# A change to a kernel

A Trainium2 kernel in Tile for eight cores. Each change is traced through the code before it is run; then its result is given, and at the end why.

## The inputs

From the reference program:

~~~python
D_MODEL = 2048
BATCH = 1
SEQ = 512
DEPTH = 1
N_META = 16
BLOCK_Q = 128
SB_HEADS = 8
SB_HEAD_DIM = 128
SB_WIDTH = SB_HEADS * SB_HEAD_DIM
DIFF_HEADS = 8
DIFF_QK_DIM = 64
DIFF_V_DIM = 2 * DIFF_QK_DIM
DIFF_QK_WIDTH = DIFF_HEADS * 2 * DIFF_QK_DIM
DIFF_WIDTH = DIFF_HEADS * DIFF_V_DIM
MIX_WIDTH = SB_WIDTH + DIFF_WIDTH
IN_SIZES = (SB_WIDTH, SB_WIDTH, SB_WIDTH, SB_WIDTH,
            DIFF_QK_WIDTH, DIFF_QK_WIDTH, DIFF_WIDTH, DIFF_WIDTH)
IN_WIDTH = 4 * SB_WIDTH + 2 * DIFF_QK_WIDTH + 2 * DIFF_WIDTH
ROPE_THETA = 500000.0
ROT_DIM = DIFF_QK_DIM // 4
RMS_EPS = 1e-6
SUBLN_EPS = 1e-5
kernel_name = "hybrid_stickbreak_diffattn_layer"
_drawn_inputs = setup_float32
def setup_float32(seed: int = 0) -> dict:
    key = jax.random.key(0)
    ks = jax.random.split(key, 13)
    f32 = jnp.float32
    x = jax.random.normal(ks[0], (BATCH, SEQ, D_MODEL), f32)
    meta = jax.random.normal(ks[1], (N_META, D_MODEL), f32)
    norm_w = 1.0 + 0.02 * jax.random.normal(ks[2], (DEPTH, D_MODEL), f32)
    w_in = jax.random.normal(ks[3], (DEPTH, D_MODEL, IN_WIDTH), f32) * D_MODEL ** -0.5
    q_norm_w = 1.0 + 0.02 * jax.random.normal(ks[4], (DEPTH, DIFF_QK_DIM), f32)
    k_norm_w = 1.0 + 0.02 * jax.random.normal(ks[5], (DEPTH, DIFF_QK_DIM), f32)
    lambda_q1 = 0.1 * jax.random.normal(ks[6], (DEPTH, DIFF_QK_DIM), f32)
    lambda_k1 = 0.1 * jax.random.normal(ks[7], (DEPTH, DIFF_QK_DIM), f32)
    lambda_q2 = 0.1 * jax.random.normal(ks[8], (DEPTH, DIFF_QK_DIM), f32)
    lambda_k2 = 0.1 * jax.random.normal(ks[9], (DEPTH, DIFF_QK_DIM), f32)
    subln_w = 1.0 + 0.02 * jax.random.normal(ks[10], (DEPTH, DIFF_V_DIM), f32)
    w_out = jax.random.normal(ks[11], (DEPTH, MIX_WIDTH, D_MODEL), f32) * MIX_WIDTH ** -0.5
    return {"x": x, "meta": meta, "norm_w": norm_w, "w_in": w_in,
            "q_norm_w": q_norm_w, "k_norm_w": k_norm_w,
            "lambda_q1": lambda_q1, "lambda_k1": lambda_k1,
            "lambda_q2": lambda_q2, "lambda_k2": lambda_k2,
            "subln_w": subln_w, "w_out": w_out}
def setup_float32(seed=0):
    import zlib
    import numpy as np
    out = dict(_drawn_inputs(seed))
    spreads = {}
    factors = {'norm_w': 3.761,
     'q_norm_w': 8.0,
     'k_norm_w': 8.0,
     'lambda_q1': 6.971,
     'lambda_k2': 8.0,
     'subln_w': 22.897}
    for name, (base, spread) in spreads.items():
        noise = np.random.default_rng([zlib.crc32(name.encode()), seed]).standard_normal(out[name].shape)
        drawn = base * np.exp(spread * noise) if base else spread * noise
        out[name] = __import__('jax').numpy.asarray(drawn.astype(out[name].dtype))
    for name, factor in factors.items():
        out[name] = (out[name] * factor).astype(out[name].dtype)
    return out
def setup_inputs():
    return {k: jnp.asarray(v).astype(jnp.bfloat16) for k, v in setup_float32(0).items()}
~~~

## The kernel

This version passes the check below.

~~~python
import math
import ml_dtypes
import numpy as np
from concourse import mybir
import concourse.bass as bass
from concourse.libnrt import PhysicalAddress, logical_to_physical_core_id, get_dma_mask_from_physical
AF = mybir.ActivationFunctionType
ALU = mybir.AluOpType
AX = mybir.AxisListType
BF = mybir.dt.bfloat16
FH = mybir.dt.float16
F32 = mybir.dt.float32
def input_shard_spec():
    return {"w_out": (None, None, ("core_a", "core_b", "hbm"))}
def _consts():
    pos = np.arange(528, dtype=np.float64)
    inv = 500000.0 ** (-np.arange(0, 16, 2, dtype=np.float64) / 16)
    ang = pos[:, None] * inv[None, :]
    c, s = np.cos(ang), np.sin(ang)
    row = np.concatenate([c, c, -s, s], axis=1)
    tab = np.zeros((128, 5, 32), np.float32)
    for b in range(4):
        tab[:, b] = row[16 + 128 * b:16 + 128 * (b + 1)]
    tab[112:, 4] = row[:16]
    ident = np.eye(128, dtype=np.float32)
    q = np.arange(128)[:, None]
    k = np.arange(128)[None, :]
    m_sb = np.where(k < q, 0.0, -1e30).astype(np.float32)
    m_df = np.where(k <= q, 0.0, -1e30).astype(np.float32)
    sel = np.zeros((128, 128), np.float32)
    for p in range(128):
        sel[p, 112 + p // 8] = 1.0
    cst = np.concatenate([ident, sel, m_sb, m_df], axis=1)
    return tab.reshape(128, 160), cst.astype(ml_dtypes.bfloat16)
def kernel(tc, ins, outs):
    nc = tc.nc
    x, meta, w, wo, out = ins["x"], ins["meta"], ins["w_in"], ins["w_out"], outs[0]
    tab_np, cst_np = _consts()
    tab_d = nc.inline_tensor(tab_np)
    cst_d = nc.inline_tensor(cst_np)
    lam_init = 0.8 - 0.6 * math.exp(0.0)
    SEGS = [(4, 5), (0, 1), (2, 6), (3, 7)]
    with tc.sbuf_pool(name="sbuf", bufs=1) as pool, tc.sbuf_pool(name="work", bufs=2) as wk, \
            tc.psum_pool(name="pst", bufs=2) as pst, tc.psum_pool(name="psa", bufs=3) as psa, \
            tc.psum_pool(name="pss", bufs=1) as pss, tc.psum_pool(name="psm", bufs=1) as psm:
        pid = nc.sync.partition_id()
        xs = pool.tile([128, 4, 2048], BF, name="xs")
        wt = pool.tile([128, 16, 8, 128], BF, name="wt")
        mt = pool.tile([16, 2048], BF, name="mt")
        mt8 = pool.tile([128, 256], BF, name="mt8")
        cst = pool.tile([128, 512], BF, name="cst")
        ident, sel, m_sb, m_df = (cst[:, i * 128:(i + 1) * 128] for i in range(4))
        idh = pool.tile([128, 128], FH, name="idh")
        tab = pool.tile([128, 5, 2, 16], F32, name="tab")
        nwr = pool.tile([16, 128], BF, name="nwr")
        wq = pool.tile([128, 2, 64], BF, name="wq")
        lv = pool.tile([128, 4, 64], BF, name="lv")
        sub = pool.tile([128, 1], BF, name="sub")
        subc = pool.tile([128, 1], F32, name="subc")
        Ss = [pool.tile([128, 17 + 128 * (b + 1)], F32, name=f"S{b}") for b in range(4)]
        wot = pool.tile([128, 16, 256], BF, name="wot")
        xres = pool.tile([128, 4, 256], BF, name="xres")
        xv = x[0].rearrange("(b p) d -> p b d", p=128)
        wv = w[0].rearrange("(k p) (s c) -> p k s c", p=128, s=8)
        nc.scalar.dma_start(out=cst[:, 0:256], in_=cst_d[:, 0:256])
        nc.scalar.dma_start(out=nwr[:], in_=ins["norm_w"][0].rearrange("(k p) -> k p", p=128))
        nc.scalar.dma_start(out=mt[:], in_=meta[:, :])
        nc.scalar.dma_start(out=mt8[:], in_=meta.rearrange("t (c d) -> (t c) d", c=8))
        def load_w(p, k0, k1):
            for g in SEGS[p]:
                nc.sync.dma_start(out=wt[:, k0:k1, g, :], in_=wv[:, k0:k1, g, bass.ds(pid * 128, 128)])
        def load_x(dc):
            nc.sync.dma_start(out=xs[:, :, dc * 256:(dc + 1) * 256], in_=xv[:, :, dc * 256:(dc + 1) * 256])
        load_x(0)
        load_w(0, 0, 2)
        load_x(1)
        load_w(0, 2, 4)
        load_x(2)
        load_x(3)
        load_w(0, 4, 8)
        load_x(4)
        load_x(5)
        load_w(0, 8, 12)
        load_x(6)
        load_x(7)
        load_w(0, 12, 16)
        load_w(1, 0, 8)
        nc.sync.dma_start(out=wq[:, 0, :], in_=ins["q_norm_w"][0].partition_broadcast(128))
        nc.sync.dma_start(out=wq[:, 1, :], in_=ins["k_norm_w"][0].partition_broadcast(128))
        nc.sync.dma_start(out=tab[:].rearrange("p a b c -> p (a b c)"), in_=tab_d[:, :])
        load_w(1, 8, 12)
        load_w(1, 12, 16)
        nc.sync.dma_start(out=cst[:, 256:512], in_=cst_d[:, 256:512])
        load_w(2, 0, 8)
        for i, n in enumerate(["lambda_q1", "lambda_k1", "lambda_q2", "lambda_k2"]):
            nc.sync.dma_start(out=lv[:, i, :], in_=ins[n][0].partition_broadcast(128))
        nc.sync.dma_start(out=sub[:], in_=ins["subln_w"].rearrange("o p -> p o"))
        load_w(2, 8, 16)
        load_w(3, 0, 8)
        load_w(3, 8, 16)
        nc.sync.dma_start(out=xres[:], in_=xv[:, :, bass.ds(pid * 256, 256)])
        nc.sync.dma_start(out=wot[:], in_=wo[0].rearrange("(t p) c -> p t c", p=128))
        mhalf = pool.tile([128, 8], F32, name="mhalf")
        one = pool.tile([128, 1], F32, name="one")
        half = pool.tile([128, 1], F32, name="half")
        nwT = pool.tile([128, 16], F32, name="nwT")
        xTm = pool.tile([128, 16, 16], FH, name="xTm")
        mraw = pool.tile([128, 4, 128], FH, name="mraw")
        aws = [pool.tile([128, 240 + 128 * b + 16], BF, name=f"aw{b}") for b in range(4)]
        wws = [pool.tile([128, 240 + 128 * b + 16], BF, name=f"ww{b}") for b in range(4)]
        yall = [pool.tile([128, 8, 256], BF, name=f"yall{b}") for b in range(4)]
        xT = pool.tile([128, 16, 512], FH, name="xT")
        ssq = pool.tile([128, 4, 4], F32, name="ssq")
        qk = [pool.tile([128, 5, 128], FH, name=f"qk{b}") for b in range(5)]
        qkS = [pool.tile([128, 2, 128], FH, name=f"qkS{b}") for b in range(5)]
        qkD = [pool.tile([128, 3, 128], FH, name=f"qkD{b}") for b in range(5)]
        raw = [pool.tile([128, 256], FH, name=f"raw{b}") for b in range(5)]
        rw = [pool.tile([128, 256], FH, name=f"rw{b}") for b in range(5)]
        wqk = pool.tile([128, 4, 64], BF, name="wqk")
        m4 = pool.tile([128, 8], F32, name="m4")
        m4e = pool.tile([128, 8], F32, name="m4e")
        vv = [pool.tile([128, 2, 128], BF, name=f"vv{b}") for b in range(5)]
        gss = [pool.tile([128, 4], F32, name=f"gss{b}") for b in range(5)]
        gse = [pool.tile([128, 4], F32, name=f"gse{b}") for b in range(5)]
        rst = [pool.tile([128, 4], F32, name=f"rst{b}") for b in range(5)]
        rr = pool.tile([128, 8], F32, name="rr")
        ms = pool.tile([128, 8], F32, name="ms")
        mss = pool.tile([128, 1], F32, name="mss")
        mssb = pool.tile([128, 1], BF, name="mssb")
        msl = pool.tile([128, 1], BF, name="msl")
        sst = pool.tile([128, 4], F32, name="sst")
        hr = pool.tile([128, 4], F32, name="hr")
        ls = pool.tile([128, 2], F32, name="ls")
        le = pool.tile([128, 2], F32, name="le")
        nlam = pool.tile([128, 1], F32, name="nlam")
        mps = psm.tile([128, 2, 16], F32, name="mps")
        acc1 = [psa.tile([128, 2, 256], F32, name="acc") for _ in range(2)]
        def wseg(k, p):
            a, b = SEGS[p]
            return wt[:, k, a:b + 1:(b - a), :]
        def transx(k):
            tp = pst.tile([128, 512], BF, name="tp")
            for b in range(4):
                nc.tensor.transpose(tp[:, b * 128:(b + 1) * 128], xs[:, b, k * 128:(k + 1) * 128], ident)
            nc.vector.tensor_scalar_mul(xT[:, k, :], tp[:], nwT[:, k:k + 1])
        def squares(b, i, on_act):
            sl = (slice(0, 1024), slice(1024, 1536), slice(1536, 2048), slice(0, 512), slice(512, 1024))[i]
            i = {3: 0, 4: 3}.get(i, i)
            j = wk.tile([128, 1024], BF, name="junka" if on_act else "junkd")
            j = j[:, 0:sl.stop - sl.start]
            if on_act:
                nc.scalar.activation(j, xs[:, b, sl], AF.Square, accum_out=ssq[:, b, i:i + 1])
            else:
                nc.vector.scalar_tensor_tensor(j, xs[:, b, sl], 1.0, xs[:, b, sl], ALU.mult, ALU.mult,
                                               accum_out=ssq[:, b, i:i + 1])
        ET = mybir.EngineType
        with tc.manual_schedule(engines={ET.PE, ET.Activation, ET.DVE, ET.Pool}):
            nc.scalar.preload_act_table_set("exp_and_others")
            for t_, v_ in ((mhalf, -0.5), (one, 1.0), (half, 0.5), (ms, 1.0)):
                nc.vector.memset(t_[:], v_)
            nc.gpsimd.memset(mraw[:], 0.0)
            for tl in yall:
                nc.gpsimd.memset(tl[:], 0.0)
            for tl in aws + wws:
                nc.gpsimd.memset(tl[:, 0:112], 0.0)
            nc.gpsimd.memset(ssq[:, 0:3, 3:4], 0.0)
            for b in range(4):
                nc.gpsimd.memset(Ss[b][:, 16 + 128 * (b + 1):17 + 128 * (b + 1)], 1.0)
            for b in range(4):
                nc.gpsimd.memset(qk[b][:, 2, 0:64], 0.0)
                nc.gpsimd.memset(qk[b][:, 4, 64:128], 0.0)
            tpn = pst.tile([128, 512], BF, name="tp")
            nc.tensor.transpose(tpn[:, 0:16], nwr[:], ident[:16, :16])
            nc.vector.tensor_copy(nwT[:], tpn[:, 0:16])
            nc.vector.tensor_copy(idh[:], ident)
            transx(0)
            tpm = pst.tile([128, 16, 16], BF, name="tp")
            for k in range(16):
                nc.tensor.transpose(tpm[:, k, :], mt[:, k * 128:(k + 1) * 128], ident[:16, :16])
            nc.vector.tensor_mul(xTm[:], tpm[:], nwT[:].unsqueeze(2).broadcast_to([128, 16, 16]))
            transx(1)
            for k in range(16):
                for b in range(4):
                    nc.tensor.matmul(acc1[b // 2][:, b % 2, :], xT[:, k, b * 128:(b + 1) * 128], wseg(k, 0),
                                     start=(k == 0 and b % 2 == 0), stop=(k == 15), skip_group_check=True)
                nc.tensor.matmul(mps[:, 0, :], wt[:, k, 5, :], xTm[:, k, :], start=(k == 0), stop=(k == 15),
                                 skip_group_check=True)
                if k == 13:
                    for b in range(3):
                        squares(b, 2, True)
                    squares(3, 2, False)
                    nc.vector.tensor_reduce(sst[:], ssq[:], AX.X, ALU.add)
                    nc.vector.tensor_scalar(ms[:, 0:4], sst[:], 1.0 / 2048, 1e-6, ALU.mult, ALU.add)
                    nc.gpsimd.tensor_tensor(rr[:, 0:5], ms[:, 0:5], mhalf[:, 0:5], ALU.pow)
                    nc.vector.tensor_scalar_mul(m4[:], ms[:], 4.0 / 128)
                    nc.vector.tensor_scalar_mul(m4e[:], ms[:], 4e-5)
                if k < 14:
                    transx(k + 2)
                if k == 4:
                    j2 = wk.tile([128, 256], BF, name="j2")
                    nc.scalar.activation(j2[:], mt8[:], AF.Square, scale=1.0 / 16, accum_out=mss[:])
                if 5 <= k <= 7:
                    squares(k - 5, 0, True)
                if k == 5:
                    squares(3, 3, False)
                if k == 7:
                    nc.vector.tensor_copy(mssb[:], mss[:])
                    nc.vector.tensor_sub(msl[:], mss[:], mssb[:])
                if k == 8:
                    squares(3, 4, False)
                if k == 10:
                    for b in range(4):
                        squares(b, 1, b < 3)
            nc.vector.tensor_copy(mraw[:, 1, 112:128], mps[:, 0, :])
        acc = {}
        def proj(key, p, b, k0, k1):
            if k0 == 0:
                acc[key] = psa.tile([128, 256], F32, name="acc")
            for k in range(k0, k1):
                nc.tensor.matmul(acc[key][:], xT[:, k, b * 128:(b + 1) * 128], wseg(k, p),
                                 start=(k == 0), stop=(k == 15))
        def rope(v, b, n):
            t1 = wk.tile([128, n, 16], F32, name="t1")
            t2 = wk.tile([128, n, 2, 8], F32, name="t2")
            cb = tab[:, b, 0:1, :].broadcast_to([128, n, 16])
            sbt = tab[:, b, 1:2, :].broadcast_to([128, n, 16])
            nc.vector.tensor_mul(t1[:], v, cb)
            nc.vector.tensor_mul(t2[:], v.rearrange("p n (h e) -> p n h e", h=2)[:, :, ::-1, :],
                                 sbt.rearrange("p n (h e) -> p n h e", h=2))
            nc.vector.tensor_add(v, t1[:], t2[:].rearrange("p n h e -> p n (h e)"))
        def GR(b):
            return (0, 1, 2, 3) if b < 4 else (2, 3)
        def DE(b):
            src = acc1[b // 2][:, b % 2, :]
            if b < 2:
                nc.scalar.activation(raw[b][:], src, AF.Copy, scale=rr[:, b:b + 1])
            else:
                nc.vector.tensor_scalar_mul(raw[b][:], src, rr[:, b:b + 1])
        def DQ(b):
            for g in GR(b):
                j = wk.tile([128, 64], F32, name="jg")
                nc.scalar.activation(j[:], raw[b][:, g * 64:(g + 1) * 64], AF.Square, accum_out=gss[b][:, g:g + 1])
        def DP(b):
            lo = GR(b)[0]
            nc.gpsimd.tensor_scalar(gse[b][:, lo:4], gss[b][:, lo:4], 1.0 / 64, 1e-6, ALU.mult, ALU.add)
            nc.gpsimd.tensor_tensor(rst[b][:, lo:4], gse[b][:, lo:4], mhalf[:, lo:4], ALU.pow)
        def DW(b):
            lo = GR(b)[0]
            nc.vector.tensor_mul(rw[b][:, lo * 64:], raw[b][:, lo * 64:],
                                 wqk[:, lo:4, :].rearrange("p g d -> p (g d)"))
        def DF(b):
            qkb = qk[b][:].rearrange("p s (c d) -> p (s c) d", c=2)
            lo = 1 if b < 4 else 2
            nc.vector.tensor_mul(qkb[:, 4 + lo:8, :], rw[b][:, lo * 64:].rearrange("p (g d) -> p g d", d=64),
                                 rst[b][:, lo:4].unsqueeze(2).broadcast_to([128, 4 - lo, 64]))
            if b < 4:
                nc.vector.tensor_scalar_mul(qkb[:, 8, :], rw[b][:, 0:64], rst[b][:, 0:1])
            rope(qkb[:, 4 + lo:(9 if b < 4 else 8), 0:16], b, 4 if b < 4 else 2)
        def smallc():
            nc.vector.tensor_scalar_mul(wqk[:, 0:2, :], wq[:, 0:1, :].broadcast_to([128, 2, 64]), 0.125)
            nc.vector.tensor_copy(wqk[:, 2:4, :], wq[:, 1:2, :].broadcast_to([128, 2, 64]))
            nc.vector.tensor_scalar_mul(hr[:], rr[:, 0:4], 0.5)
        def consts():
            nc.vector.tensor_scalar_mul(subc[:], sub[:], 1.0 - lam_init)
            lj = wk.tile([128, 2, 64], F32, name="lj")
            for i in range(2):
                nc.vector.scalar_tensor_tensor(lj[:, i, :], lv[:, 2 * i, :], 1.0, lv[:, 2 * i + 1, :], ALU.mult,
                                               ALU.mult, accum_out=ls[:, i:i + 1])
            nc.scalar.activation(le[:], ls[:], AF.Exp)
            nc.vector.tensor_sub(nlam[:], le[:, 1:2], le[:, 0:1])
            nc.vector.tensor_scalar_add(nlam[:], nlam[:], -lam_init)
        sacc = {}
        def S(b, h):
            if b == 0 and h == 0:
                sacc[0] = psa.tile([128, 2, 256], F32, name="acc")
            if b == 2 and h == 0:
                sacc[1] = pss.tile([128, 2, 256], F32, name="sacc", offset=0)
            for k in range(h * 8, h * 8 + 8):
                nc.tensor.matmul(sacc[b // 2][:, b % 2, :], xT[:, k, b * 128:(b + 1) * 128], wseg(k, 1),
                                 start=(k == 0 and b % 2 == 0), stop=(k == 15), skip_group_check=True)
        def SE(b):
            for c in (b - 1, b):
                src = sacc[b // 2][:, c % 2, :].rearrange("p (s c) -> p s c", s=2)
                nc.scalar.activation(qk[c][:, 0:2, :], src, AF.Copy, scale=rr[:, c:c + 1])
        def TD(b):
            tp = pst.tile([128, 3, 128], FH, name="tp")
            for s in range(3):
                nc.tensor.transpose(tp[:, s, :], qk[b][:, 2 + s, :], idh[:])
            if b < 3:
                nc.scalar.copy(qkD[b][:], tp[:])
            else:
                nc.vector.tensor_copy(qkD[b][:], tp[:])
        def TS(b):
            tp = pst.tile([128, 2, 128], FH, name="tp")
            for s in range(2):
                nc.tensor.transpose(tp[:, s, :], qk[b][:, s, :], idh[:])
            if b < 2:
                nc.scalar.copy(qkS[b][:], tp[:])
            else:
                nc.vector.tensor_copy(qkS[b][:], tp[:])
        def KDb():
            mnp = pst.tile([128, 128], FH, name="tp")
            nc.tensor.transpose(mnp[:], mraw[:, 1, :], idh[:])
            nc.scalar.activation(raw[4][:, 128:256], mnp[:], AF.Copy, scale=rr[:, 4:5])
        def KSa():
            for k in range(16):
                nc.tensor.matmul(mps[:, 1, :], wt[:, k, 1, :], xTm[:, k, :], start=(k == 0), stop=(k == 15),
                                 skip_group_check=True)
            nc.scalar.copy(mraw[:, 0, 112:128], mps[:, 1, :])
        def KSb():
            mnp = pst.tile([128, 128], FH, name="tp")
            nc.tensor.transpose(mnp[:], mraw[:, 0, :], idh[:])
            nc.scalar.activation(qk[4][:, 1, :], mnp[:], AF.Copy, scale=rr[:, 4:5])
        def Kc(s):
            tp = pst.tile([128, 128], FH, name="tp")
            nc.tensor.transpose(tp[:], qk[4][:, s, :], idh[:])
            dst = qkS[4][:, 1, 112:128] if s == 1 else qkD[4][:, 1, 112:128]
            nc.scalar.copy(dst, tp[:, 112:128])
        def VMa():
            mps2 = psm.tile([128, 2, 16], F32, name="mps")
            for s in (0, 1):
                for k in range(16):
                    nc.tensor.matmul(mps2[:, s, :], wt[:, k, SEGS[2][s], :], xTm[:, k, :], start=(k == 0),
                                     stop=(k == 15), skip_group_check=True)
            nc.vector.tensor_copy(mraw[:, 2:4, 112:128], mps2[:])
        def VMb():
            mnp = pst.tile([128, 2, 128], FH, name="tp")
            for s in range(2):
                nc.tensor.transpose(mnp[:, s, :], mraw[:, 2 + s, :], idh[:])
            nc.scalar.activation(vv[0][:], mnp[:], AF.Copy, scale=rr[:, 4:5])
        def VE(b):
            nc.scalar.activation(vv[b + 1][:], acc[("v", b)][:].rearrange("p (s c) -> p s c", s=2), AF.Copy,
                                 scale=rr[:, b:b + 1])
        def M3(b, h):
            proj(("v", b), 2, b, h * 8, h * 8 + 8)
            if h == 1:
                VE(b)
        scn = [0]
        e5s, es, ss = {}, {}, {}
        def scores(b, qT, qs, ks, mask):
            n = 128 * (b + 1)
            if b == 3:
                sc = pss.tile([128, 1024], F32, name=f"scw{scn[0]}", offset=0)
                o = 496
            else:
                sc = pss.tile([128, 512], F32, name=f"sc{scn[0]}", offset=2048 * (scn[0] % 2))
                o = 0
            scn[0] += 1
            lq = qT[b][:, qs, :]
            nc.tensor.matmul(sc[:, o:o + 16], lq, qT[4][:, ks, 112:128], start=True, stop=(b == 3),
                             skip_group_check=True)
            for c in range(b + 1):
                nc.tensor.matmul(sc[:, o + 16 + c * 128:o + 144 + c * 128], lq, qT[c][:, ks, :],
                                 start=(b == 3 and c == 0), stop=(c < b), skip_group_check=True)
            nc.tensor.matmul(sc[:, o + n - 112:o + 16 + n], ident, mask, start=False, stop=True, skip_group_check=True)
            return sc[:, o:o + 16 + n]
        kps = {}
        def SSa(b):
            L = 16 + 128 * (b + 1)
            sc = scores(b, qkS, 0, 1, m_sb)
            t = wk.tile([128, 528], F32, name="t")
            nc.scalar.activation(t[:, 0:L], sc, AF.Tanh, scale=-0.5 / math.sqrt(128.0))
            kp = kps[b] = wk.tile([128, 528], F32, name="kp")
            nc.scalar.activation(kp[:, 0:L], t[:, 0:L], AF.Identity, scale=0.5, bias=half[:])
        def SSb(b):
            L = 16 + 128 * (b + 1)
            S = Ss[b]
            nc.vector.tensor_tensor_scan(out=S[:, 0:L][:, ::-1], data0=kps[b][:, 0:L][:, ::-1],
                                         data1=one[:].broadcast_to([128, L]), initial=1.0,
                                         op0=ALU.mult, op1=ALU.mult)
        def SSc(b):
            L = 16 + 128 * (b + 1)
            eng = nc.vector if b == 3 else nc.gpsimd
            eng.tensor_tensor(aws[b][:, 112:112 + L], Ss[b][:, 1:L + 1], Ss[b][:, 0:L], ALU.subtract)
        def SD(b, c):
            L = 16 + 128 * (b + 1)
            sc = scores(b, qkD, 2 - 2 * c, 1, m_df)
            mx = wk.tile([128, 1], F32, name="mx")
            nc.vector.tensor_reduce(mx[:], sc, AX.X, ALU.max, negate=True)
            e = es[b, c] = wk.tile([128, 528], BF, name=f"e{c}")
            s = ss[b, c] = wk.tile([128, 1], F32, name=f"s{c}")
            nc.scalar.activation(e[:, 0:L], sc, AF.Exp, bias=mx[:], accum_out=s[:])
        def SDb(b):
            L = 16 + 128 * (b + 1)
            ri = wk.tile([128, 1], F32, name="ri")
            nc.vector.reciprocal(ri[:], ss[b, 1][:])
            cf = wk.tile([128, 1], F32, name="cf")
            nc.vector.scalar_tensor_tensor(cf[:], ss[b, 0][:], nlam[:], ri[:], ALU.mult, ALU.mult)
            e5 = e5s[b] = pool.tile([128, 1], F32, name=f"e5{b}")
            nc.vector.scalar_tensor_tensor(e5[:], ss[b, 0][:], m4e[:, b:b + 1], ss[b, 0][:], ALU.mult, ALU.mult)
            nc.vector.scalar_tensor_tensor(wws[b][:, 112:112 + L], es[b, 1][:, 0:L], cf[:], es[b, 0][:, 0:L],
                                           ALU.mult, ALU.add)
        gates = [pool.tile([128, 256], F32, name=f"gates{b}") for b in range(4)]
        mixT = [pool.tile([128, 256], BF, name=f"mixT{b}") for b in range(4)]
        mixall = [pool.tile([128, 8, 256], BF, name=f"mixall{b}") for b in range(4)]
        yb = [pool.tile([128, 256], BF, name=f"yb{b}") for b in range(4)]
        sTs, mixs, ros, oas = {}, {}, {}, {}
        def M4(b, h):
            proj(("g", b), 3, b, h * 8, h * 8 + 8)
        def GE(b):
            a = acc[("g", b)]
            tg = wk.tile([128, 256], F32, name="tg")
            nc.scalar.activation(tg[:], a[:], AF.Tanh, scale=hr[:, b:b + 1])
            nc.vector.scalar_tensor_tensor(gates[b][:], tg[:], 1.0, a[:], ALU.add, ALU.mult)
        def T(b):
            for vi, src in ((0, aws[b]), (1, wws[b])):
                tp = pst.tile([128, 5, 128], BF, name="tp")
                sT = sTs[b, vi] = wk.tile([128, 5, 128], BF, name=f"sT{vi}")
                n = b + 2
                for c in range(n):
                    nc.tensor.transpose(tp[:, c, :], src[:, c * 128:(c + 1) * 128], ident)
                if vi == 0:
                    nc.vector.tensor_copy(sT[:, 0:n, :], tp[:, 0:n, :])
                else:
                    nc.scalar.copy(sT[:, 0:n, :], tp[:, 0:n, :])
        def PV(b):
            n = b + 2
            o = psa.tile([128, 256], F32, name="acc")
            for vi in (1, 0):
                for c in range(n):
                    nc.tensor.matmul(o[:, vi * 128:(vi + 1) * 128], sTs[b, vi][:, c, :], vv[c][:, vi, :],
                                     start=(c == 0), stop=(c == n - 1))
            mix = mixs[b] = wk.tile([128, 256], BF, name="mix")
            jo = wk.tile([128, 128], F32, name="jo")
            os_ = wk.tile([128, 1], F32, name="os")
            nc.scalar.activation(jo[:], o[:, 128:256], AF.Square, accum_out=os_[:])
            nc.vector.scalar_tensor_tensor(mix[:, 0:128], o[:, 0:128], hr[:, b:b + 1], gates[b][:, 0:128],
                                           ALU.mult, ALU.mult)
            nc.vector.scalar_tensor_tensor(os_[:], os_[:], m4[:, b:b + 1], e5s[b][:], ALU.mult, ALU.add)
            ro = ros[b] = wk.tile([128, 1], F32, name="ro")
            nc.gpsimd.tensor_tensor(ro[:], os_[:], mhalf[:, 0:1], ALU.pow)
            oas[b] = o
        def PVb(b):
            nc.vector.scalar_tensor_tensor(mixs[b][:, 128:256], oas[b][:, 128:256], ros[b][:], gates[b][:, 128:256],
                                           ALU.mult, ALU.mult)
        def MT(b):
            tp = pst.tile([128, 2, 128], BF, name="tp")
            for j in range(2):
                nc.tensor.transpose(tp[:, j, :], mixs[b][:, j * 128:(j + 1) * 128], ident)
            nc.vector.tensor_copy(mixT[b][:, 0:128], tp[:, 0, :])
            nc.vector.tensor_scalar_mul(mixT[b][:, 128:256], tp[:, 1, :], subc[:])
            cc.remote_dma_broadcast_einops(mixall[b][:], mixT[b][:], remote_sem=sems[b], repeat="R p f -> S p R f")
            cc.wait_inc(sems[b], 16, acquire=[mixall[b][:]])
        def send_mask(src, dst):
            return get_dma_mask_from_physical(src, dst) if src != dst else 0xFFFF
        def send_y(b):
            for arm in tc.SwitchCoreId(engines=[ET.Pool], n=128):
                rank = arm.logical % 8
                root = arm.logical - rank
                cores = [logical_to_physical_core_id(root + r, arm.node_id_4) for r in range(8)]
                pa = PhysicalAddress.from_phys(cores[0], node_id=arm.node_id_4)
                cc.remote_dma(yall[b][:, rank, :], yb[b][:], remote_sem=sems[4 + b], pid=pa.pnc, routing_id=pa.rid,
                              dma_engine_mask=send_mask(int(arm) % 128, cores[0]))
                if rank == 0:
                    cc.wait_inc(sems[4 + b], sum(bin(send_mask(c, cores[0])).count("1") for c in cores),
                                acquire=[yall[b][:]])
        def O(b):
            y = psa.tile([128, 256], F32, name="acc")
            for i in range(16):
                j, r = i // 8, i % 8
                nc.tensor.matmul(y[:], mixall[b][:, r, j * 128:(j + 1) * 128], wot[:, j * 8 + r, :],
                                 start=(i == 0), stop=(i == 15))
            nc.vector.tensor_add(yb[b][:], y[:], xres[:, b, :])
            send_y(b)
        with tc.collective(replica_groups=[list(range(8))],
                           shared_outs=[t[:] for t in mixall] + [t[:] for t in yall], sems=8) as cc:
            sems = cc.sems
            with tc.manual_schedule(engines={ET.PE, ET.Pool, ET.Activation, ET.DVE}):
                S(0, 0)
                DE(0), DE(2), DE(1), DE(3), smallc()
                S(1, 0)
                DQ(0), DW(0), KDb(), DQ(1), DW(1), DP(0), DW(2), DW(3)
                S(2, 0)
                DP(1), DQ(2), DF(0), DQ(4), DP(2), DW(4), DF(1)
                S(3, 0)
                DQ(3), DP(4), DF(2), DP(3), DF(4)
                S(0, 1), S(1, 1), SE(1), KSa(), TD(0), DF(3), S(2, 1), TD(1), TS(0), TS(1), Kc(3), KSb()
                S(3, 1), SE(3), consts(), TD(2), TD(3), Kc(1), VMa(), TS(2), TS(3)
                SSa(3), M3(0, 0), SSb(3), VMb(), M3(0, 1), SD(3, 0), M3(1, 0), SSc(3), M3(1, 1), SD(3, 1), M3(2, 0)
                SSa(2), SDb(3), SSb(2), SSc(2), M3(2, 1), SD(2, 0), M3(3, 0), SD(2, 1)
                M3(3, 1), SDb(2), SSa(1), M4(3, 0), SSb(1), SSc(1), SD(1, 0), T(3)
                M4(3, 1), SD(1, 1), GE(3), PV(3), SDb(1), SSa(0)
                M4(2, 0), SSb(0), SSc(0), PVb(3), T(2), SD(0, 0), M4(2, 1), GE(2), MT(3), SD(0, 1), PV(2), SDb(0)
                M4(1, 0), PVb(2), T(1), M4(1, 1), GE(1), MT(2), PV(1)
                T(0), M4(0, 0), PVb(1), O(3), MT(1), M4(0, 1), GE(0), PV(0), O(2), PVb(0), MT(0), O(1), O(0)
        for b in (3, 2, 1, 0):
            nc.sync.dma_start(out=out[0, b * 128:(b + 1) * 128, :], in_=yall[b][:].rearrange("p r c -> p (r c)"))
~~~

## The check

Each version is built for the chip and then run in the instruction-level simulator with its race detector on. The run must end, and the outputs must be finite and agree with the reference within bounds. A version can fail by a data race, a semaphore race, a deadlock, NaN or inf, wrong values, a read of memory that it has not written, or a refusal by the build. The simulator fills memory that was never written with NaN and refuses most reads of bytes that still belong to an earlier tile. Tile gives a tile its slot at its first write; tiles of one tag take their slots in the order in which the code first writes them, while other ready work may be reordered; a deadlock over slots is found when the kernel is built.

## Change 1, to the kernel above

~~~diff
--- before.py
+++ after.py
@@ -11,7 +11,8 @@
 FH = mybir.dt.float16
 F32 = mybir.dt.float32
 def input_shard_spec():
-    return {"w_out": (None, None, ("core_a", "core_b", "hbm"))}
+    eight = ("core_a", "core_b", "hbm")
+    return {"w_out": (None, None, eight), "x": (None, None, eight), "meta": (None, eight), "norm_w": (None, eight)}
 def _consts():
     pos = np.arange(528, dtype=np.float64)
     inv = 500000.0 ** (-np.arange(0, 16, 2, dtype=np.float64) / 16)
@@ -27,10 +28,7 @@
     k = np.arange(128)[None, :]
     m_sb = np.where(k < q, 0.0, -1e30).astype(np.float32)
     m_df = np.where(k <= q, 0.0, -1e30).astype(np.float32)
-    sel = np.zeros((128, 128), np.float32)
-    for p in range(128):
-        sel[p, 112 + p // 8] = 1.0
-    cst = np.concatenate([ident, sel, m_sb, m_df], axis=1)
+    cst = np.concatenate([ident, m_sb, m_df], axis=1)
     return tab.reshape(128, 160), cst.astype(ml_dtypes.bfloat16)
 def kernel(tc, ins, outs):
     nc = tc.nc
@@ -44,73 +42,47 @@
             tc.psum_pool(name="pst", bufs=2) as pst, tc.psum_pool(name="psa", bufs=3) as psa, \
             tc.psum_pool(name="pss", bufs=1) as pss, tc.psum_pool(name="psm", bufs=1) as psm:
         pid = nc.sync.partition_id()
-        xs = pool.tile([128, 4, 2048], BF, name="xs")
+        xs = pool.tile([128, 4, 256], BF, name="xs")
         wt = pool.tile([128, 16, 8, 128], BF, name="wt")
-        mt = pool.tile([16, 2048], BF, name="mt")
-        mt8 = pool.tile([128, 256], BF, name="mt8")
-        cst = pool.tile([128, 512], BF, name="cst")
-        ident, sel, m_sb, m_df = (cst[:, i * 128:(i + 1) * 128] for i in range(4))
+        mt = pool.tile([128, 256], BF, name="mt")
+        cst = pool.tile([128, 384], BF, name="cst")
+        ident, m_sb, m_df = (cst[:, i * 128:(i + 1) * 128] for i in range(3))
         idh = pool.tile([128, 128], FH, name="idh")
         tab = pool.tile([128, 5, 2, 16], F32, name="tab")
-        nwr = pool.tile([16, 128], BF, name="nwr")
+        nwb = pool.tile([128, 2], BF, name="nwb")
         wq = pool.tile([128, 2, 64], BF, name="wq")
         lv = pool.tile([128, 4, 64], BF, name="lv")
         sub = pool.tile([128, 1], BF, name="sub")
         subc = pool.tile([128, 1], F32, name="subc")
         Ss = [pool.tile([128, 17 + 128 * (b + 1)], F32, name=f"S{b}") for b in range(4)]
         wot = pool.tile([128, 16, 256], BF, name="wot")
-        xres = pool.tile([128, 4, 256], BF, name="xres")
         xv = x[0].rearrange("(b p) d -> p b d", p=128)
         wv = w[0].rearrange("(k p) (s c) -> p k s c", p=128, s=8)
-        nc.scalar.dma_start(out=cst[:, 0:256], in_=cst_d[:, 0:256])
-        nc.scalar.dma_start(out=nwr[:], in_=ins["norm_w"][0].rearrange("(k p) -> k p", p=128))
-        nc.scalar.dma_start(out=mt[:], in_=meta[:, :])
-        nc.scalar.dma_start(out=mt8[:], in_=meta.rearrange("t (c d) -> (t c) d", c=8))
-        def load_w(p, k0, k1):
+        nc.sync.dma_start(out=xs[:], in_=xv)
+        nc.scalar.dma_start(out=cst[:, 0:128], in_=cst_d[:, 0:128])
+        nc.scalar.dma_start(out=nwb[:], in_=ins["norm_w"][0].rearrange("(j p) -> p j", p=128))
+        nc.vector.memset(mt[:], 0.0)
+        nc.scalar.dma_start(out=mt[112:128, :], in_=meta[:, :])
+        def load_w(p, j):
             for g in SEGS[p]:
-                nc.sync.dma_start(out=wt[:, k0:k1, g, :], in_=wv[:, k0:k1, g, bass.ds(pid * 128, 128)])
-        def load_x(dc):
-            nc.sync.dma_start(out=xs[:, :, dc * 256:(dc + 1) * 256], in_=xv[:, :, dc * 256:(dc + 1) * 256])
-        load_x(0)
-        load_w(0, 0, 2)
-        load_x(1)
-        load_w(0, 2, 4)
-        load_x(2)
-        load_x(3)
-        load_w(0, 4, 8)
-        load_x(4)
-        load_x(5)
-        load_w(0, 8, 12)
-        load_x(6)
-        load_x(7)
-        load_w(0, 12, 16)
-        load_w(1, 0, 8)
-        nc.sync.dma_start(out=wq[:, 0, :], in_=ins["q_norm_w"][0].partition_broadcast(128))
-        nc.sync.dma_start(out=wq[:, 1, :], in_=ins["k_norm_w"][0].partition_broadcast(128))
-        nc.sync.dma_start(out=tab[:].rearrange("p a b c -> p (a b c)"), in_=tab_d[:, :])
-        load_w(1, 8, 12)
-        load_w(1, 12, 16)
-        nc.sync.dma_start(out=cst[:, 256:512], in_=cst_d[:, 256:512])
-        load_w(2, 0, 8)
-        for i, n in enumerate(["lambda_q1", "lambda_k1", "lambda_q2", "lambda_k2"]):
-            nc.sync.dma_start(out=lv[:, i, :], in_=ins[n][0].partition_broadcast(128))
-        nc.sync.dma_start(out=sub[:], in_=ins["subln_w"].rearrange("o p -> p o"))
-        load_w(2, 8, 16)
-        load_w(3, 0, 8)
-        load_w(3, 8, 16)
-        nc.sync.dma_start(out=xres[:], in_=xv[:, :, bass.ds(pid * 256, 256)])
-        nc.sync.dma_start(out=wot[:], in_=wo[0].rearrange("(t p) c -> p t c", p=128))
+                nc.sync.dma_start(out=wt[:, j::2, g, :], in_=wv[:, j::2, g, bass.ds(pid * 128, 128)])
+        def hold_w(p, j):
+            for g in SEGS[p]:
+                nc.gpsimd.memset(wt[0:1, j, g, 0:1], 0.0)
         mhalf = pool.tile([128, 8], F32, name="mhalf")
         one = pool.tile([128, 1], F32, name="one")
         half = pool.tile([128, 1], F32, name="half")
-        nwT = pool.tile([128, 16], F32, name="nwT")
-        xTm = pool.tile([128, 16, 16], FH, name="xTm")
+        nwT = pool.tile([128, 2], F32, name="nwT")
+        xTm = pool.tile([128, 8, 32], FH, name="xTm")
+        xm = [[pool.tile([128, 256], FH, name=f"xm{j}{h}") for h in range(2)] for j in range(2)]
+        xmm = pool.tile([128, 2, 16], FH, name="xmm")
+        xTp = [[pool.tile([128, 8, 256], FH, name=f"xTp{j}{h}") for h in range(2)] for j in range(2)]
+        ssp = pool.tile([128, 5], F32, name="ssp")
+        ssa = pool.tile([128, 8, 5], F32, name="ssa")
         mraw = pool.tile([128, 4, 128], FH, name="mraw")
         aws = [pool.tile([128, 240 + 128 * b + 16], BF, name=f"aw{b}") for b in range(4)]
         wws = [pool.tile([128, 240 + 128 * b + 16], BF, name=f"ww{b}") for b in range(4)]
         yall = [pool.tile([128, 8, 256], BF, name=f"yall{b}") for b in range(4)]
-        xT = pool.tile([128, 16, 512], FH, name="xT")
-        ssq = pool.tile([128, 4, 4], F32, name="ssq")
         qk = [pool.tile([128, 5, 128], FH, name=f"qk{b}") for b in range(5)]
         qkS = [pool.tile([128, 2, 128], FH, name=f"qkS{b}") for b in range(5)]
         qkD = [pool.tile([128, 3, 128], FH, name=f"qkD{b}") for b in range(5)]
@@ -125,10 +97,7 @@
         rst = [pool.tile([128, 4], F32, name=f"rst{b}") for b in range(5)]
         rr = pool.tile([128, 8], F32, name="rr")
         ms = pool.tile([128, 8], F32, name="ms")
-        mss = pool.tile([128, 1], F32, name="mss")
-        mssb = pool.tile([128, 1], BF, name="mssb")
-        msl = pool.tile([128, 1], BF, name="msl")
-        sst = pool.tile([128, 4], F32, name="sst")
+        sst = pool.tile([128, 5], F32, name="sst")
         hr = pool.tile([128, 4], F32, name="hr")
         ls = pool.tile([128, 2], F32, name="ls")
         le = pool.tile([128, 2], F32, name="le")
@@ -138,86 +107,93 @@
         def wseg(k, p):
             a, b = SEGS[p]
             return wt[:, k, a:b + 1:(b - a), :]
-        def transx(k):
-            tp = pst.tile([128, 512], BF, name="tp")
+        def xk(k, b):
+            return xTp[k % 2][b // 2][:, k // 2, (b % 2) * 128:(b % 2 + 1) * 128]
+        def xmk(k):
+            return xTm[:, k // 2, (k % 2) * 16:(k % 2 + 1) * 16]
+        ET = mybir.EngineType
+        load_w(0, 0)
+        with tc.collective(replica_groups=[list(range(8))],
+                           shared_outs=[t[:] for tt in xTp for t in tt] + [xTm[:], ssa[:]], sems=6) as cc, \
+                tc.manual_schedule(engines={ET.PE, ET.Activation, ET.DVE, ET.Pool}):
+            xsem = cc.sems
+            def gather(i, dst, src):
+                cc.remote_dma_broadcast_einops(dst, src, remote_sem=xsem[i], repeat="R p f -> S p R f")
+                cc.wait_inc(xsem[i], 16, acquire=[dst])
+            nc.scalar.preload_act_table_set("exp_and_others")
+            nc.vector.tensor_copy(nwT[:], nwb[:])
+            for j in range(2):
+                for h in range(2):
+                    tp = pst.tile([128, 256], BF, name="tp")
+                    for b in range(2):
+                        nc.tensor.transpose(tp[:, b * 128:(b + 1) * 128], xs[:, 2 * h + b, j * 128:(j + 1) * 128], ident)
+                    nc.vector.tensor_scalar_mul(xm[j][h][:], tp[:], nwT[:, j:j + 1])
+            gather(0, xTp[0][0][:], xm[0][0][:])
+            gather(1, xTp[0][1][:], xm[0][1][:])
             for b in range(4):
-                nc.tensor.transpose(tp[:, b * 128:(b + 1) * 128], xs[:, b, k * 128:(k + 1) * 128], ident)
-            nc.vector.tensor_scalar_mul(xT[:, k, :], tp[:], nwT[:, k:k + 1])
-        def squares(b, i, on_act):
-            sl = (slice(0, 1024), slice(1024, 1536), slice(1536, 2048), slice(0, 512), slice(512, 1024))[i]
-            i = {3: 0, 4: 3}.get(i, i)
-            j = wk.tile([128, 1024], BF, name="junka" if on_act else "junkd")
-            j = j[:, 0:sl.stop - sl.start]
-            if on_act:
-                nc.scalar.activation(j, xs[:, b, sl], AF.Square, accum_out=ssq[:, b, i:i + 1])
-            else:
-                nc.vector.scalar_tensor_tensor(j, xs[:, b, sl], 1.0, xs[:, b, sl], ALU.mult, ALU.mult,
-                                               accum_out=ssq[:, b, i:i + 1])
-        ET = mybir.EngineType
-        with tc.manual_schedule(engines={ET.PE, ET.Activation, ET.DVE, ET.Pool}):
-            nc.scalar.preload_act_table_set("exp_and_others")
+                jk = wk.tile([128, 256], BF, name="junka")
+                nc.scalar.activation(jk[:], xs[:, b, :], AF.Square, accum_out=ssp[:, b:b + 1])
+            jk = wk.tile([128, 256], BF, name="junka")
+            nc.scalar.activation(jk[:], mt[:], AF.Square, accum_out=ssp[:, 4:5])
+            tp = pst.tile([128, 2, 128], BF, name="tp")
+            for j in range(2):
+                nc.tensor.transpose(tp[:, j, :], mt[:, j * 128:(j + 1) * 128], ident)
+            nc.vector.tensor_mul(xmm[:], tp[:, :, 112:128], nwT[:].unsqueeze(2).broadcast_to([128, 2, 16]))
+            gather(4, ssa[:], ssp[:])
+            gather(5, xTm[:], xmm[:].rearrange("p j t -> p (j t)"))
+            hold_w(0, 1)
+            gather(2, xTp[1][0][:], xm[1][0][:])
+            gather(3, xTp[1][1][:], xm[1][1][:])
+            hold_w(1, 0)
             for t_, v_ in ((mhalf, -0.5), (one, 1.0), (half, 0.5), (ms, 1.0)):
                 nc.vector.memset(t_[:], v_)
+            nc.vector.tensor_copy(idh[:], ident)
             nc.gpsimd.memset(mraw[:], 0.0)
-            for tl in yall:
-                nc.gpsimd.memset(tl[:], 0.0)
-            for tl in aws + wws:
-                nc.gpsimd.memset(tl[:, 0:112], 0.0)
-            nc.gpsimd.memset(ssq[:, 0:3, 3:4], 0.0)
-            for b in range(4):
-                nc.gpsimd.memset(Ss[b][:, 16 + 128 * (b + 1):17 + 128 * (b + 1)], 1.0)
             for b in range(4):
                 nc.gpsimd.memset(qk[b][:, 2, 0:64], 0.0)
                 nc.gpsimd.memset(qk[b][:, 4, 64:128], 0.0)
-            tpn = pst.tile([128, 512], BF, name="tp")
-            nc.tensor.transpose(tpn[:, 0:16], nwr[:], ident[:16, :16])
-            nc.vector.tensor_copy(nwT[:], tpn[:, 0:16])
-            nc.vector.tensor_copy(idh[:], ident)
-            transx(0)
-            tpm = pst.tile([128, 16, 16], BF, name="tp")
-            for k in range(16):
-                nc.tensor.transpose(tpm[:, k, :], mt[:, k * 128:(k + 1) * 128], ident[:16, :16])
-            nc.vector.tensor_mul(xTm[:], tpm[:], nwT[:].unsqueeze(2).broadcast_to([128, 16, 16]))
-            transx(1)
-            for k in range(16):
-                for b in range(4):
-                    nc.tensor.matmul(acc1[b // 2][:, b % 2, :], xT[:, k, b * 128:(b + 1) * 128], wseg(k, 0),
-                                     start=(k == 0 and b % 2 == 0), stop=(k == 15), skip_group_check=True)
-                nc.tensor.matmul(mps[:, 0, :], wt[:, k, 5, :], xTm[:, k, :], start=(k == 0), stop=(k == 15),
-                                 skip_group_check=True)
-                if k == 13:
-                    for b in range(3):
-                        squares(b, 2, True)
-                    squares(3, 2, False)
-                    nc.vector.tensor_reduce(sst[:], ssq[:], AX.X, ALU.add)
-                    nc.vector.tensor_scalar(ms[:, 0:4], sst[:], 1.0 / 2048, 1e-6, ALU.mult, ALU.add)
-                    nc.gpsimd.tensor_tensor(rr[:, 0:5], ms[:, 0:5], mhalf[:, 0:5], ALU.pow)
-                    nc.vector.tensor_scalar_mul(m4[:], ms[:], 4.0 / 128)
-                    nc.vector.tensor_scalar_mul(m4e[:], ms[:], 4e-5)
-                if k < 14:
-                    transx(k + 2)
-                if k == 4:
-                    j2 = wk.tile([128, 256], BF, name="j2")
-                    nc.scalar.activation(j2[:], mt8[:], AF.Square, scale=1.0 / 16, accum_out=mss[:])
-                if 5 <= k <= 7:
-                    squares(k - 5, 0, True)
-                if k == 5:
-                    squares(3, 3, False)
-                if k == 7:
-                    nc.vector.tensor_copy(mssb[:], mss[:])
-                    nc.vector.tensor_sub(msl[:], mss[:], mssb[:])
-                if k == 8:
-                    squares(3, 4, False)
-                if k == 10:
-                    for b in range(4):
-                        squares(b, 1, b < 3)
+            nc.vector.tensor_reduce(sst[:], ssa[:].rearrange("p r c -> p c r"), AX.X, ALU.add)
+            nc.vector.tensor_scalar(ms[:, 0:5], sst[:], 1.0 / 2048, 1e-6, ALU.mult, ALU.add)
+            nc.gpsimd.tensor_tensor(rr[:, 0:5], ms[:, 0:5], mhalf[:, 0:5], ALU.pow)
+            nc.vector.tensor_scalar_mul(m4[:], ms[:], 4.0 / 128)
+            nc.vector.tensor_scalar_mul(m4e[:], ms[:], 4e-5)
+            for tl in aws + wws:
+                nc.gpsimd.memset(tl[:, 0:112], 0.0)
+            for b in range(4):
+                nc.gpsimd.memset(Ss[b][:, 16 + 128 * (b + 1):17 + 128 * (b + 1)], 1.0)
+            for tl in yall:
+                nc.gpsimd.memset(tl[:], 0.0)
+            for j in range(2):
+                for h in range(2):
+                    for k in range(j, 16, 2):
+                        for b in (2 * h, 2 * h + 1):
+                            nc.tensor.matmul(acc1[h][:, b % 2, :], xk(k, b), wseg(k, 0),
+                                             start=(k == 0 and b % 2 == 0), stop=(k == 15), skip_group_check=True)
+                for k in range(j, 16, 2):
+                    nc.tensor.matmul(mps[:, 0, :], wt[:, k, 5, :], xmk(k), start=(k == 0), stop=(k == 15),
+                                     skip_group_check=True)
             nc.vector.tensor_copy(mraw[:, 1, 112:128], mps[:, 0, :])
+        load_w(0, 1)
+        load_w(1, 0)
+        nc.sync.dma_start(out=wq[:, 0, :], in_=ins["q_norm_w"][0].partition_broadcast(128))
+        nc.sync.dma_start(out=wq[:, 1, :], in_=ins["k_norm_w"][0].partition_broadcast(128))
+        nc.sync.dma_start(out=tab[:].rearrange("p a b c -> p (a b c)"), in_=tab_d[:, :])
+        load_w(1, 1)
+        nc.sync.dma_start(out=cst[:, 128:384], in_=cst_d[:, 128:384])
+        load_w(2, 0)
+        for i, n in enumerate(["lambda_q1", "lambda_k1", "lambda_q2", "lambda_k2"]):
+            nc.sync.dma_start(out=lv[:, i, :], in_=ins[n][0].partition_broadcast(128))
+        nc.sync.dma_start(out=sub[:], in_=ins["subln_w"].rearrange("o p -> p o"))
+        load_w(2, 1)
+        load_w(3, 0)
+        load_w(3, 1)
+        nc.sync.dma_start(out=wot[:], in_=wo[0].rearrange("(t p) c -> p t c", p=128))
         acc = {}
         def proj(key, p, b, k0, k1):
             if k0 == 0:
                 acc[key] = psa.tile([128, 256], F32, name="acc")
             for k in range(k0, k1):
-                nc.tensor.matmul(acc[key][:], xT[:, k, b * 128:(b + 1) * 128], wseg(k, p),
+                nc.tensor.matmul(acc[key][:], xk(k, b), wseg(k, p),
                                  start=(k == 0), stop=(k == 15))
         def rope(v, b, n):
             t1 = wk.tile([128, n, 16], F32, name="t1")
@@ -276,7 +252,7 @@
             if b == 2 and h == 0:
                 sacc[1] = pss.tile([128, 2, 256], F32, name="sacc", offset=0)
             for k in range(h * 8, h * 8 + 8):
-                nc.tensor.matmul(sacc[b // 2][:, b % 2, :], xT[:, k, b * 128:(b + 1) * 128], wseg(k, 1),
+                nc.tensor.matmul(sacc[b // 2][:, b % 2, :], xk(k, b), wseg(k, 1),
                                  start=(k == 0 and b % 2 == 0), stop=(k == 15), skip_group_check=True)
         def SE(b):
             for c in (b - 1, b):
@@ -304,7 +280,7 @@
             nc.scalar.activation(raw[4][:, 128:256], mnp[:], AF.Copy, scale=rr[:, 4:5])
         def KSa():
             for k in range(16):
-                nc.tensor.matmul(mps[:, 1, :], wt[:, k, 1, :], xTm[:, k, :], start=(k == 0), stop=(k == 15),
+                nc.tensor.matmul(mps[:, 1, :], wt[:, k, 1, :], xmk(k), start=(k == 0), stop=(k == 15),
                                  skip_group_check=True)
             nc.scalar.copy(mraw[:, 0, 112:128], mps[:, 1, :])
         def KSb():
@@ -320,7 +296,7 @@
             mps2 = psm.tile([128, 2, 16], F32, name="mps")
             for s in (0, 1):
                 for k in range(16):
-                    nc.tensor.matmul(mps2[:, s, :], wt[:, k, SEGS[2][s], :], xTm[:, k, :], start=(k == 0),
+                    nc.tensor.matmul(mps2[:, s, :], wt[:, k, SEGS[2][s], :], xmk(k), start=(k == 0),
                                      stop=(k == 15), skip_group_check=True)
             nc.vector.tensor_copy(mraw[:, 2:4, 112:128], mps2[:])
         def VMb():
@@ -460,7 +436,7 @@
                 j, r = i // 8, i % 8
                 nc.tensor.matmul(y[:], mixall[b][:, r, j * 128:(j + 1) * 128], wot[:, j * 8 + r, :],
                                  start=(i == 0), stop=(i == 15))
-            nc.vector.tensor_add(yb[b][:], y[:], xres[:, b, :])
+            nc.vector.tensor_add(yb[b][:], y[:], xs[:, b, :])
             send_y(b)
         with tc.collective(replica_groups=[list(range(8))],
                            shared_outs=[t[:] for t in mixall] + [t[:] for t in yall], sems=8) as cc:
~~~

### Trace

1. The hunks in order.
 - `input_shard_spec`: `x` and `meta` are split over their last axis and `norm_w` over its feature axis, eight ways, 256 features a core.
 - `_consts`: `sel` goes; `cst` shrinks to 384 columns.
 - Tiles and loads: `xs` [128,4,256]; `mt` [128,256]; `nwb` [128,2]; `xres`, `mt8`, `nwr` go; `load_w(p, j)` now takes a parity; `hold_w` is new.
 - New tiles `xm`, `xmm`, `xTp`, `ssp`, `ssa`; `xTm` becomes [128,8,32]; `xT` and `ssq` go.
 - Statistics: `mss`, `mssb`, `msl` go; `sst` becomes [128,5].
 - The first block becomes a collective with six semaphores, six gathers, memsets, statistics and projection 0; most loads move below it.
 - `proj`, `S`, `KSa`, `VMa` read through `xk` and `xmk`; `O` adds `xs`.

2. Shard indexing. Is feature chunk k found where `xk` looks? Core r holds features 256r to 256r+255, so its local half j is k = 2r+j. `xTp[k % 2][b // 2][:, k // 2, ...]` gives for k=0 parity 0, rank 0; for k=7 parity 1, rank 3; for k=15 parity 1, rank 7. Row block b=3 is `xTp[.][1]`, columns 128 to 255, and `xm[j][1]` was filled from blocks 2 and 3 in that order. The two sides match. `xTm` slot r holds 32 columns, j-major, and `xmk(k)` takes `(k % 2) * 16`, which also matches. The residual formerly read columns `pid * 256`, the same 256 columns as the shard, given the rank order that the `w_out` shard already uses with `yall[b][:, rank, :]`.

3. Gathers. Each has its own semaphore `xsem[i]`, i = 0 to 5, with `sems=6`, and waits for 16, so two gathers cannot fill each other's count. Sources are written first: `xm` by `tensor_scalar_mul`, `ssp` by five accumulating Squares (columns 0 to 3 and 4), `xmm` by the product. `ssa` is [128,8,5] against `ssp` [128,5]; `xTm` [128,8,32] against 32 columns. All cores issue in one order, so no core waits for a send that another has put behind an opposite wait.

4. Meta. `nc.vector.memset(mt[:], 0.0)` precedes the DMA into rows 112 to 127, so all 128 rows are defined. The transposes give tokens in columns 112 to 127, and `tp[:, :, 112:128]` reads those. Column 4 of `ssp` is zero on rows 0 to 111, hence `ms` is 1e-6 there and `rr` is 1000. Does that 1000 reach a result? `mraw` is zeroed outside columns 112 to 127, so the transposed rows 0 to 111 are zero and 0 × 1000 is 0. It is harmless. The former code left `ms[:, 4]` at 1.0; the new value is the meta row's own mean square.

5. Statistics. `ssa[:].rearrange("p r c -> p c r")` reduces over eight ranks to five sums, each of 2048 squares; `1.0 / 2048` fits. `ms` is memset to 1.0 before `ms[:, 0:5]` is overwritten, and columns 5 to 7 keep 1.0 for `m4`. No column is undefined.

6. PSUM groups. For h=0 the order is k=0,b=0 (start), k=0,b=1 (no start), then k=2 to 14. The first matmul clears the bank's bits and the second overwrites its clear columns, as the Trainium skill's PSUM page describes for two groups in one bank. In j=1, k=1 has `start` false and adds; k=15 stops. `mps[:, 0, :]` starts at k=0 in its own pool. Group control closes.

7. Weights. Who writes each chunk of `wt` before its first read? Before the block there is one call, `load_w(0, 0)`, with `SEGS[0]` = (4, 5):
 `nc.sync.dma_start(out=wt[:, j::2, g, :], ...)`
 With j=0 it writes k = 0, 2, ..., 14 for segments 4 and 5. Inside the block the only writes to `wt` are the two holds: `nc.gpsimd.memset(wt[0:1, j, g, 0:1], 0.0)`. `hold_w(0, 1)` writes one element, partition 0, k=1, column 0, in segments 4 and 5. `hold_w(1, 0)` does the same at k=0 in segments 0 and 1.

8. The projection loop, by hand. Trip j=0, h=0: `wseg(0, 0)` reads `wt[:, 0, 4:6:1, :]`, loaded. Through k=14 all chunks are loaded, and the same for h=1 and for `wt[:, k, 5, :]`. Trip j=1, h=0, k=1, b=0: `wseg(1, 0)` reads `wt[:, 1, 4:6, :]`, 128 partitions by 256 columns. Of these 32768 elements, two have been written, the hold's zeros. At k=3, and likewise to k=15, none has been written. The `mps` matmuls read `wt[:, 1, 5, :]` to `wt[:, 15, 5, :]` in the same state.

9. Could the load still come first? `load_w(0, 1)` stands after `nc.vector.tensor_copy(mraw[:, 1, 112:128], mps[:, 0, :])`, at the indentation of the outer body, so after the whole block has been traced. Dependencies follow the access history in the order of the code: the matmuls are recorded as readers of odd k when the only earlier writers are the holds. The later DMA is a write after those reads, so it has to wait for them. The hold delays the DMA, but a hold is not a load, and nothing makes the matmul wait for bytes whose writer comes later. Reordering cannot turn that edge round. The read is therefore of unwritten SBUF on every schedule and every core.

10. Is it a race or a hang instead? The write-after-read edge orders the DMA behind the matmuls, so the pair is ordered, in the wrong direction. The DMA waits for the holds and the matmuls, which do not wait for it, so no cycle appears here.

11. Do old bytes serve? `wt` is a single tile in a `bufs=1` pool with no predecessor of its tag; its odd chunks hold whatever the simulator put there, NaN. That NaN would enter `acc1` and `mps`, and then `raw`, `qk` and the scores.

12. The rest. `load_w(1, 0)` to `load_w(3, 1)` are coded before the block with `S`, `KSa`, `VMa` and `M4`, so those readers follow their writers. `cst[:, 0:128]` holds `ident` before the transposes; masks in 128 to 383 arrive before `scores`. The `nwb` load has 2-byte runs, which the skill's DMA page makes slow, with one descriptor per element, 256 in all; that is far below 65,535. The SBUF change removes about 16 KiB of `xs` and 2 KiB of `xres` per partition while `xTp` takes the 16 KiB that `xT` had, so space does not grow.

13. Weighing. Sharding, gathers, statistics and accumulation close. The projection's j=1 half reads odd chunks of segments 4 and 5 before any instruction ordered ahead of it has loaded them, certain on every schedule. The forecast is a failure by a read of never-written memory at k=1; NaN further on would be the consequence of that same read.

Verdict before the run: it reads memory that it has not written, or goes out of bounds (chance of passing: 4 in 100).

### Result

The version read memory that it had not written, or went out of bounds.

~~~text
concourse.bass_interp.WorkerFailure: Worker process crashed during simulation: 2 (exit code 1), 6 (exit code 1), 7 (exit code 1), 8 (exit code 1)
Worker 2 raised RuntimeError: Attempt to read data for sbuf tensor wt_117 (id: 7) accessed memory that's partially uninitialized
(The other workers' errors are in this exception's `raised`, and on stderr.)
~~~

## Trying a fix

Step 9 of the trace found this fault. The message's `wt_117 (id: 7)`, from worker 2, is the tile `wt`, whose odd chunks of segments 4 and 5 are read before `load_w(0, 1)` is coded. The repair codes that load after `hold_w(0, 1)` and before the projection.

~~~diff
--- before.py
+++ after.py
@@ -164,4 +164,6 @@
             for tl in yall:
                 nc.gpsimd.memset(tl[:], 0.0)
+        load_w(0, 1)
+        with tc.manual_schedule(engines={ET.PE, ET.Activation, ET.DVE, ET.Pool}):
             for j in range(2):
                 for h in range(2):
@@ -174,5 +176,4 @@
                                      skip_group_check=True)
             nc.vector.tensor_copy(mraw[:, 1, 112:128], mps[:, 0, :])
-        load_w(0, 1)
         load_w(1, 0)
         nc.sync.dma_start(out=wq[:, 0, :], in_=ins["q_norm_w"][0].partition_broadcast(128))
~~~

Odd chunks now have a load as their last writer before the j=1 matmuls, and the hold's zeros are overwritten. The load waits only for a Pool memset that needs no projection, so no cycle appears. No tile or gather is added. The projection now runs outside the first collective, as later readers of `xTp` already do. The statistics' use and the second collective, untested behind the crash, are the remaining risk; a pass is likelier than not. Chance of passing: 76 in 100.

The patched version passed the check.

The pass confirms that the j=1 matmuls now read loaded weights and that the code behind the crash, statistics and second collective included, meets the check; it was not run on a chip. The patch cures the fault and keeps the change's holds and gathers. It gives up only the placing of projection 0 inside the first collective and its schedule. Directly after `hold_w(0, 1)` is another place for the load, not tried.

## Why change 1 failed

The deciding rule comes from how Tile records accesses in code order: a read depends on the writers coded before it, and a writer coded later waits for the read. Before the change every `load_w(0, ...)` stood ahead of the projection loop. A chip would multiply whatever bytes SBUF held there, so the numbers would most likely be wrong there too (inferred, not run).

The trace in hindsight. Steps 7 to 9 decided it, and they hold.

Step 12 is false in "removes about 16 KiB of `xs`": `xs` falls from 4 × 2048 × 2 bytes, 16 KiB per partition, to 4 × 256 × 2 bytes, 2 KiB, so 14 KiB go, and 16 KiB only together with the 2 KiB of `xres`. Its conclusion that space does not grow is not upset by this. Its order of loads is right, since the block it means is the one with `S`, `KSa`, `VMa` and `M4`.

Step 11's "NaN" was not reached: the read itself was refused. Steps 2 and 3 rested on rank order and 16 per gather; the patched version's pass supports both.

To carry over. When loads of one tile are split by index and moved around a block that reads it, list for each index the writer coded before the first reader; a one-element write that holds back a DMA does not fill the tile.
